# A change to a kernel

A Trainium2 kernel in Tile for eight cores. Each change is traced through the code before it is run; then its result is given, and at the end why.

## The inputs

From the reference program:

~~~python
D_MODEL = 1024
BATCH = 1
SEQ = 512
DEPTH = 2
N_HEADS_A = 8
D_COMP_A = 32
D_V_A = 2 * D_COMP_A
WIDTH_A = N_HEADS_A * D_V_A
ROPE_DIMS = D_COMP_A // 4
ROPE_THETA = 500000.0
Q_BLOCK = 128
WIDTH_B = 512
CONV_WIDTH = 31
N_GROUPS_C = 4
GROUP_C = 128
WIDTH_C = N_GROUPS_C * GROUP_C
N_BRANCH = 3
IN_WIDTH = 3 * WIDTH_A + 2 * WIDTH_B + WIDTH_C
D_FF = -(-8 * D_MODEL // (3 * 256)) * 256
EPS = 1e-6
kernel_name = 'hybrid_diffattn_conformer_fnet_gated'
_drawn_inputs = setup_float32
def setup_float32(seed: int = 0) -> dict:
    key = jax.random.key(0)
    ks = jax.random.split(key, 24)
    f32 = jnp.float32
    L, D = DEPTH, D_MODEL
    def nrm(k, shape, scale):
        return jax.random.normal(k, shape, f32) * scale
    return {
        'x': nrm(ks[0], (BATCH, SEQ, D), 1.0),
        'norm1_g': 1.0 + nrm(ks[1], (L, D), 0.02),
        'w_in': nrm(ks[2], (L, D, IN_WIDTH), D ** -0.5),
        'qnorm_g': 1.0 + nrm(ks[3], (L, D_COMP_A), 0.02),
        'knorm_g': 1.0 + nrm(ks[4], (L, D_COMP_A), 0.02),
        'lambda_q1': nrm(ks[5], (L, D_COMP_A), 0.1),
        'lambda_k1': nrm(ks[6], (L, D_COMP_A), 0.1),
        'lambda_q2': nrm(ks[7], (L, D_COMP_A), 0.1),
        'lambda_k2': nrm(ks[8], (L, D_COMP_A), 0.1),
        'subln_g': 1.0 + nrm(ks[9], (L, D_V_A), 0.02),
        'w_proj_a': nrm(ks[10], (L, WIDTH_A, D), WIDTH_A ** -0.5),
        'conv_w': nrm(ks[11], (L, CONV_WIDTH, WIDTH_B), CONV_WIDTH ** -0.5),
        'conv_b': nrm(ks[12], (L, WIDTH_B), 0.02),
        'conv_ln_g': 1.0 + nrm(ks[13], (L, WIDTH_B), 0.02),
        'conv_ln_b': nrm(ks[14], (L, WIDTH_B), 0.02),
        'w_proj_b': nrm(ks[15], (L, WIDTH_B, D), WIDTH_B ** -0.5),
        'w_proj_c': nrm(ks[16], (L, WIDTH_C, D), WIDTH_C ** -0.5),
        'w_gate': nrm(ks[17], (L, D, N_BRANCH * D), D ** -0.5),
        'b_gate': nrm(ks[18], (L, N_BRANCH * D), 0.02),
        'w_out': nrm(ks[19], (L, D, D), D ** -0.5),
        'norm2_g': 1.0 + nrm(ks[20], (L, D), 0.02),
        'w_ffn_in': nrm(ks[21], (L, D, 2 * D_FF), D ** -0.5),
        'w_ffn_out': nrm(ks[22], (L, D_FF, D), D_FF ** -0.5),
    }
def setup_float32(seed=0):
    import zlib
    import numpy as np
    out = dict(_drawn_inputs(seed))
    spreads = {}
    factors = {'qnorm_g': 4.694,
     'knorm_g': 6.361,
     'lambda_k2': 3.086,
     'subln_g': 4.676,
     'conv_b': 3.154,
     'conv_ln_g': 5.307,
     'conv_ln_b': 5.81,
     'b_gate': 8.0,
     'norm2_g': 3.223}
    for name, (base, spread) in spreads.items():
        noise = np.random.default_rng([zlib.crc32(name.encode()), seed]).standard_normal(out[name].shape)
        drawn = base * np.exp(spread * noise) if base else spread * noise
        out[name] = __import__('jax').numpy.asarray(drawn.astype(out[name].dtype))
    for name, factor in factors.items():
        out[name] = (out[name] * factor).astype(out[name].dtype)
    return out
def setup_inputs():
    return {k: jnp.asarray(v).astype(jnp.bfloat16) for k, v in setup_float32(0).items()}
~~~

## The kernel

This version passes the check below. Parts that the changes do not touch are left out, as marked.

~~~python
import math
import numpy as np
import ml_dtypes
import concourse.bass as bass
from concourse import mybir
AF = mybir.ActivationFunctionType
ALU = mybir.AluOpType
AX = mybir.AxisListType
BF = mybir.dt.bfloat16
F32 = mybir.dt.float32
I32 = mybir.dt.int32
EPS = 1e-6
E = mybir.EngineType
S = 512
NC_ = 2
T = S // NC_
NB = T // 128
DFF = 2816
FC = DFF // 8
NEWTON = 2
def input_shard_spec():
    return {}
def _consts():
# ... lines 24 to 38 left out
    C = (np.cos(an) * nrm).reshape(4, 128, 2, 256)
    Sn = (np.sin(an) * nrm).reshape(4, 128, 2, 256)
    tab = np.stack([C, Sn], axis=3)
    tab = tab.transpose(2, 1, 0, 3, 4).reshape(2, 128, 4 * 512).astype(b16)
    return cb, cf, tab
def kernel(tc, ins, outs):
    nc = tc.nc
# ... lines 46 to 52 left out
    V, A, PE, GP = nc.vector, nc.scalar, nc.tensor, nc.gpsimd
    with tc.sbuf_pool(name="w", bufs=1) as wp, tc.sbuf_pool(name="wk", bufs=2) as wk, tc.sbuf_pool(name="w1", bufs=1) as w1, \
# ... lines 55 to 57 left out
        def mm_t(shape, dt=F32):
            return pmm.tile(shape, dt, name="mm", tag="mm")
        def at_t(shape, dt=F32):
            return pat.tile(shape, dt, name="at", tag="at")
        def sm_t(shape, dt=F32):
            return psm_.tile(shape, dt, name="sm", tag="sm")
        rb = {}
        for l in range(2):
            for c in range(NC_):
                for n in ("ab", "mg", "x2", "a2"):
                    rb[n, l, c] = rb[n, 0, c] if l else wp.tile([128, 8, T], BF, name=f"r_{n}{c}")
                rb["s2", l, c] = wp.tile([128, 8, NB], F32, name=f"r_s2{l}{c}")
            rb["fr", l] = rb["fr", 0] if l else wp.tile([128, 8, 256], BF, name="r_fr")
            rb["cs", l] = wp.tile([128, 8, 8], F32, name=f"r_cs{l}")
        for c in range(NC_):
            rb["x3", c] = wp.tile([128, 8, T], BF, name=f"r_x3{c}")
            rb["s3", c] = wp.tile([128, 8, NB], F32, name=f"r_s3{c}")
        NSEM = 2 * (5 * NC_ + 2 + NC_) + 3 * NC_
        with tc.collective(replica_groups=G8, shared_outs=[t[:] for t in {id(t): t for t in rb.values()}.values()], sems=NSEM) as cc:
            sem_it = iter(cc.sems)
            def xchg(dst, src, **kw):
                sm = next(sem_it)
                inc = cc.remote_dma_broadcast_einops(dst, src, remote_sem=sm, **kw)
                cc.wait_inc(sm, inc, acquire=[dst])
            x = ins["x"]
            xts = [wk.tile([128, NB, 1024], BF, name=f"xt{i}", tag="ao") for i in range(2)]
# ... lines 84 to 86 left out
            def ld(**kw):
                hold(nc.sync.dma_start(**kw))
            gd = GP.dma_start
            W = [{}, {}]
            held = []
            def hold(dma):
                for after in held:
                    tc.add_manual_dep(dma.ins, after.ins.name, mybir.DependencyInfo(mybir.DependencyClass.Sync, mybir.DependencyReason.DATA), reason="load order")
            def load_win(l):
                w = W[l]["win"] = wp.tile([128, 8, 448], BF, name=f"win{l}", tag="win")
                wv = ins["w_in"][l].rearrange("(k p) f -> p k f", p=128)
                for i in range(5):
                    ld(out=w[:, :, 64 * i:64 * i + 64], in_=wv[:, :, bass.ds(pid * 64 + 512 * i, 64)])
                    if i == 1 and l == 0:
                        ld(out=xts[1][:], in_=xv[:, NB:2 * NB, :])
                        ld(out=rowq[:, 0:64], in_=ins["qnorm_g"].rearrange("l e -> (l e)").unsqueeze(0))
                        ld(out=rowq[:, 64:128], in_=ins["knorm_g"].rearrange("l e -> (l e)").unsqueeze(0))
                ld(out=w[:, :, 320:448], in_=wv[:, :, bass.ds((pid // 2) * 128 + 2560, 128)])
            def load_wg(l):
                w = W[l]["wg"] = wp.tile([128, 8, 384], BF, name=f"wg{l}", tag="wg")
                wv = ins["w_gate"][l].rearrange("(k p) f -> p k f", p=128)
                for b in range(3):
                    ld(out=w[:, :, 128 * b:128 * b + 128], in_=wv[:, :, bass.ds(pid * 128 + 1024 * b, 128)])
            def load_proj(l):
                w = W[l]
                w["wab"] = wp.tile([128, 8, 128], BF, name=f"wab{l}", tag="wab")
                w["wc"] = wp.tile([128, 4, 128], BF, name=f"wc{l}", tag="wc")
                ld(out=w["wab"][0:64], in_=ins["w_proj_a"][l].rearrange("(k p) f -> p k f", p=64)[:, :, own])
                ld(out=w["wab"][64:128], in_=ins["w_proj_b"][l].rearrange("(k p) f -> p k f", p=64)[:, :, own])
                ld(out=w["wc"][:], in_=ins["w_proj_c"][l].rearrange("(k p) f -> p k f", p=128)[:, :, own])
            def load_wo(l):
                w = W[l]["wo"] = wp.tile([128, 8, 128], BF, name=f"wo{l}", tag="wo")
                ld(out=w[:], in_=ins["w_out"][l].rearrange("(k p) f -> p k f", p=128)[:, :, own])
            def load_wfi(l):
                w = W[l]["wfi"] = wp.tile([128, 8, 704], BF, name=f"wfi{l}", tag="wfi")
                wv = ins["w_ffn_in"][l].rearrange("(k p) f -> p k f", p=128)
                ld(out=w[:, :, 0:FC], in_=wv[:, :, bass.ds(pid * FC, FC)])
                ld(out=w[:, :, FC:2 * FC], in_=wv[:, :, bass.ds(pid * FC + DFF, FC)])
            def load_wfo(l):
                w = W[l]["wfo"] = wp.tile([128, 3, 1024], BF, name=f"wfo{l}", tag="wfo")
                wv = ins["w_ffn_out"][l]
                ld(out=w[:, 0:2, :], in_=wv[bass.ds(pid * FC, 256), :].rearrange("(i p) f -> p i f", p=128))
                ld(out=w[0:96, 2, :], in_=wv[bass.ds(pid * FC + 256, 96), :])
            sm = wp.tile([64, 128], BF, name="smalls")
            V.memset(sm[:], 0.0)
            smg = wp.tile([8, 128], BF, name="smg")
            rowq = wp.tile([1, 128], BF, name="rowq")
            row = wk.tile([1, 384], BF, name="row", tag="l2")
            cbt = wp.tile([128, 578], BF, name="cbt")
# ... lines 136 to 143 left out
            cosd_t = wp.tile([128, 64], F32, name="cosd_t")
            ld(out=cosd_t[:], in_=cfd[:, :])
            cosd = cosd_t[:].rearrange("p (b t e) -> p b t e", b=4, t=2)
            kT = wp.tile([128, 2, 512], BF, name="kT")
            qT = wp.tile([128, 2, 512], BF, name="qT")
            GP.memset(kT[96:97, :, :], 1.0)
            vt = wp.tile([128, 4, 72], BF, name="vt")
            GP.memset(vt[:, :, 64:65], 1.0)
            gpad = wp.tile([128, 544], BF, name="gpad")
            GP.memset(gpad[:], 0.0)
            mxt = [wp.tile([128, 2 * NB, 32], BF, name=f"mxt{i}") for i in range(2)]
# ... lines 155 to 168 left out
            tab = wp.tile([128, 4, 512], BF, name="tab")
            xo_tok = wk.tile([128, 4, 128], BF, name="xo_tok", tag="l2")
# ... lines 171 to 174 left out
            load_wo(0)
            def run(g, n=10 ** 6):
                for _ in range(n):
                    if next(g, None) is None:
                        break
            def later(n, g):
                for _ in range(n):
                    yield 1
                yield from g
            def par(*gens):
                gens = list(gens)
                while gens:
                    gens = [g for g in gens if next(g, None) is not None]
            def rsqrt(v, y, n):
                u = wk.tile([128, n], F32, name=f"rs_u{n}")
                V.tensor_scalar(y.bitcast(I32), v.bitcast(I32), -0.5, float(0x5F3759DF), op0=ALU.mult, op1=ALU.add)
                yield 1
                for _ in range(NEWTON):
                    V.scalar_tensor_tensor(u[:], y, -0.5, y, op0=ALU.mult, op1=ALU.mult)
                    yield 1
                    V.tensor_tensor(u[:], u[:], v, op=ALU.mult)
                    yield 1
                    V.scalar_tensor_tensor(y, u[:], 1.5, y, op0=ALU.add, op1=ALU.mult)
                    yield 1
            def hilo(h, cols, n, scale):
                V.tensor_scalar(h[:, 0, :], cols, scale, None, op0=ALU.mult)
                yield 1
                V.scalar_tensor_tensor(h[:, 1, :], cols, scale, h[:, 0, :], op0=ALU.mult, op1=ALU.subtract)
                yield 1
            def hl_t(n):
                return wk.tile([128, 2, n], BF, name=f"hl{n}", tag=f"hl{n}")
            def spread(ps, h, b, P):
                for i in range(2):
                    PE.matmul(ps, h[:, i, b:b + 1].to_broadcast([128, P]), ident, start=(i == 0), stop=(i == 1))
            def bcast(h, n, dst):
                ps = sm_t([128, n * 128])
                for b in range(n):
                    spread(ps[:, b * 128:(b + 1) * 128], h, b, 128)
                A.activation(dst, ps[:], AF.Copy)
            warm = wk.tile([128, 1], F32, name="warm")
            V.memset(warm[:], 0.0)
            A.activation(warm[:], warm[:], AF.Exp)
            wz = wp.tile([128, 512], BF, name="wz")
            V.memset(wz[:], 0.0)
            def busy(ps, n):
                for _ in range(n):
                    PE.matmul(ps, wz[:, 0:128], wz[:], start=True, stop=True)
            psd = mm_t([128, 512])
            busy(psd[:], 8)
            psg = sm_t([128, 8], BF)
            PE.transpose(psg[:], smg[:], ident[0:8, 0:8])
            g1 = wp.tile([128, 8], F32, name="g1")
            V.tensor_copy(g1[:], psg[:])
            vxp = wp.tile([128, 4], F32, name="vxp")
            vx = wp.tile([128, 4], F32, name="vx0")
            rs0 = wp.tile([128, 4], F32, name="rs0")
            rbc0 = wp.tile([128, 512], F32, name="rbc0")
            wq_hi = w1.tile([128, 8, 128], BF, name="wq_hi")
            wq_lo = w1.tile([128, 8, 128], BF, name="wq_lo")
            w0 = W[0]["win"]
            def x_in(c):
                for h in range(2):
                    ps = at_t([128, 4, T], BF)
                    for k in range(4):
                        for b in range(NB):
                            PE.transpose(ps[:, k, b * 128:(b + 1) * 128], xts[c][:, b, (4 * h + k) * 128:(4 * h + k + 1) * 128], ident)
                    V.tensor_copy(rb["x3", c][:, 4 * h:4 * h + 4, :], ps[:])
            def x_g(c, ks):
                for k in ks:
                    A.activation(rb["x2", 0, c][:, k, :], rb["x3", c][:, k, :], AF.Copy, scale=g1[:, k:k + 1])
            def x_stat(c):
                for b in range(NB):
                    junk = wk.tile([128, 1024], BF, name="junk", tag="l1")
                    A.activation(junk[:], xts[c][:, b, :], AF.Square, accum_out=vxp[:, c * NB + b:c * NB + b + 1])
            def x_vx(c):
                V.tensor_scalar(vx[:, c * NB:(c + 1) * NB], vxp[:, c * NB:(c + 1) * NB], 1.0 / 1024, EPS, op0=ALU.mult, op1=ALU.add)
            def w_hilo(k):
                A.activation(wq_hi[:, k, :], w0[:, k, 0:128], AF.Copy, scale=g1[:, k:k + 1])
                V.scalar_tensor_tensor(wq_lo[:, k, :], w0[:, k, 0:128], g1[:, k:k + 1], wq_hi[:, k, :], op0=ALU.mult, op1=ALU.subtract)
            gqk = wp.tile([128, 2, 4, 32], F32, name="gqk")
            def gqk_in():
                prow = sm_t([128, 128])
                PE.matmul(prow[:], ones[0:1, :], rowq[:], start=True, stop=True)
                for l in range(2):
                    V.tensor_copy(gqk[:, l].rearrange("p (a b) e -> p a b e", a=2),
                                  prow[:].rearrange("p (a l e) -> p l a e", a=2, l=2)[:, l].unsqueeze(2).to_broadcast([128, 2, 2, 32]))
            smT = wp.tile([128, 64], F32, name="smT")
            smh = wp.tile([128, 64], F32, name="smh")
            nlam = wp.tile([128, 2], F32, name="nlam")
            sgt = wp.tile([128, 2, 64], F32, name="sgt")
            dgw = []
            def small_params():
                psm = sm_t([128, 64], BF)
                PE.transpose(psm[:], sm[:], ident[0:64, 0:64])
                V.tensor_copy(smT[:], psm[:])
                V.tensor_scalar(smh[:], psm[:], 0.5, None, op0=ALU.mult)
                taps = wp.tile([128, 32], BF, name="taps")
                V.tensor_copy(taps[:], smh[:, 32:64])
                V.tensor_copy(smT[0:64, 17:23], smT[64:128, 17:23])
                V.tensor_copy(smh[0:64, 17:23], smh[64:128, 17:23])
                for l in range(2):
                    d = wp.tile([128, 16, 64], BF, name=f"dgw{l}")
                    GP.tensor_tensor(d[:], eye2.unsqueeze(1).to_broadcast([128, 16, 64]),
                                    taps[:, 16 * l:16 * l + 16].unsqueeze(2).to_broadcast([128, 16, 64]), op=ALU.mult)
                    dgw.append(d)
            def lam_params():
                prow = sm_t([128, 384])
                PE.matmul(prow[:], ones[0:1, :], row[:], start=True, stop=True)
                rowb = wk.tile([128, 384], F32, name="rowb", tag="l1")
                A.activation(rowb[:], prow[:], AF.Copy)
                lamp = wk.tile([128, 2, 64], F32, name="lamp")
                rl = rowb[:, 128:384].rearrange("p (i t e) -> p i t e", i=2, t=2)
                V.tensor_tensor(lamp[:], rl[:, :, 0], rl[:, :, 1], op=ALU.mult)
                lams = wk.tile([128, 4], F32, name="lams")
                V.tensor_reduce(lams[:], lamp[:].rearrange("p i (l e) -> p (i l) e", l=2), axis=AX.X, op=ALU.add)
                lame = wk.tile([128, 4], F32, name="lame")
                A.activation(lame[:], lams[:], AF.Exp)
                V.tensor_tensor(nlam[:], lame[:, 2:4], lame[:, 0:2], op=ALU.subtract)
                for l in range(2):
                    li = 0.8 - 0.6 * math.exp(-0.3 * l)
                    V.tensor_scalar(nlam[:, l:l + 1], nlam[:, l:l + 1], -li, None, op0=ALU.add)
                    V.tensor_scalar(sgt[:, l, :], rowb[:, 64 * l:64 * l + 64], 1.0 - li, None, op0=ALU.mult)
            xo = [wk.tile([128, T], F32, name=f"xo0_{c}", tag=f"xr{c}") for c in range(NC_)]
            def x_own():
                ps = sm_t([128, 512], BF)
                for b in range(4):
                    PE.transpose(ps[:, b * 128:(b + 1) * 128], xo_tok[:, b, :], ident)
                for c in range(NC_):
                    A.activation(xo[c][:], ps[:, c * T:(c + 1) * T], AF.Copy)
            xq = [rb["x3", c][:] for c in range(NC_)]
            xin = [rb["x2", 0, c][:] for c in range(NC_)]
            vxc = [vx[:, c * NB:(c + 1) * NB] for c in range(NC_)]
            rsc = [rs0[:, c * NB:(c + 1) * NB] for c in range(NC_)]
            rbc = [rbc0[:, c * T:(c + 1) * T] for c in range(NC_)]
            xown = [xo[c][:] for c in range(NC_)]
            def qk_in(l, c):
                w, X = W[l], xq[c]
                P1 = mm_t([128, NB, 128])
                for b in range(NB):
                    for k in range(8):
                        lt = X[:, k, b * 128:(b + 1) * 128]
                        if l == 0:
                            PE.matmul(P1[:, b, :], lt, wq_hi[:, k, :], start=(k == 0), stop=False)
                            PE.matmul(P1[:, b, :], lt, wq_lo[:, k, :], start=False, stop=(k == 7))
                        else:
                            PE.matmul(P1[:, b, :], lt, w["win"][:, k, 0:128], start=(k == 0), stop=(k == 7))
                return P1
            def qk_sq(P1):
                sq = wk.tile([128, NB, 128], F32, name="qk_sq")
                A.activation(sq[:], P1[:], AF.Square)
                return sq
            def qk_chain(l, c, P1, sq, qk3):
                b0 = c * NB
                t1 = wk.tile([128, NB, 4, 32], F32, name="qk_t1")
                ra = wk.tile([128, NB, 4, 8], F32, name="ra")
                rb_ = wk.tile([128, NB, 4, 8], F32, name="rbb")
                cw = cosd[:, b0:b0 + NB]
                def rope():
                    V.tensor_tensor(ra[:], t1[:, :, :, 0:8], cw[:, :, 0].unsqueeze(2).to_broadcast([128, NB, 4, 8]), op=ALU.mult)
                    yield 1
                    V.tensor_tensor(rb_[:], t1[:, :, :, 0:8], cw[:, :, 1].unsqueeze(2).to_broadcast([128, NB, 4, 8]), op=ALU.mult)
                    yield 1
                    V.tensor_tensor(t1[:, :, :, 0:4], ra[:, :, :, 0:4], rb_[:, :, :, 4:8], op=ALU.subtract)
                    yield 1
                    V.tensor_tensor(t1[:, :, :, 4:8], ra[:, :, :, 4:8], rb_[:, :, :, 0:4], op=ALU.add)
                    yield 1
                V.tensor_tensor(t1[:], P1[:].rearrange("p b (g e) -> p b g e", g=4),
                                gqk[:, l].unsqueeze(1).to_broadcast([128, NB, 4, 32]), op=ALU.mult)
                yield 1
                ms = wk.tile([128, NB, 4], F32, name="qk_ms")
                V.tensor_reduce(ms[:], sq[:].rearrange("p b (g e) -> p b g e", g=4), axis=AX.X, op=ALU.add)
                yield 1
                r = rope()
                run(r, 1)
                V.tensor_scalar(ms[:], ms[:], 1.0 / 32, None, op0=ALU.mult)
                run(r, 1)
                V.scalar_tensor_tensor(ms[:], vxc[c].unsqueeze(2).to_broadcast([128, NB, 4]), EPS, ms[:], op0=ALU.mult, op1=ALU.add)
                run(r, 1)
                yield 1
                rq = wk.tile([128, NB * 4], F32, name="rq")
                for _ in rsqrt(ms[:].rearrange("p b g -> p (b g)"), rq[:], NB * 4):
                    run(r, 1)
                    yield 1
                qf = wk.tile([128, NB * 4, 32], F32, name="qf")
                V.tensor_tensor(qf[:], t1[:].rearrange("p b g e -> p (b g) e"), rq[:].unsqueeze(2).to_broadcast([128, NB * 4, 32]), op=ALU.mult)
                yield 1
                qfv = qf[:].rearrange("p (b g) e -> p b g e", g=4)
                A.activation(qk3[:, :, :, 0:32], qfv, AF.Copy)
                A.activation(qk3[:, :, 0:2, 64:96], qfv[:, :, 0:2], AF.Copy)
                A.activation(qk3[:, :, 2:4, 32:64], qfv[:, :, 2:4], AF.Copy)
                yield 1
                V.tensor_tensor(qk3[:, :, 0:2, 32:64], qfv[:, :, 0:2], qk3[:, :, 0:2, 0:32], op=ALU.subtract)
                V.tensor_tensor(qk3[:, :, 2:4, 64:96], qfv[:, :, 2:4], qk3[:, :, 2:4, 0:32], op=ALU.subtract)
                yield 1
            def q3_t(c):
                return wk.tile([128, NB, 4, 96], BF, name=f"qk3{c}", tag="qk3")
            def tk(c, qk3):
                for t_, dstT in ((1, kT), (0, qT)):
                    pk = at_t([128, 2, T], BF)
                    for j in range(2):
                        for b in range(NB):
                            PE.transpose(pk[0:96, j, b * 128:(b + 1) * 128], qk3[:, b, 2 * t_ + j, :], ident)
                    if t_:
                        V.tensor_copy(dstT[0:96, :, c * T:(c + 1) * T], pk[0:96])
                    else:
                        A.activation(dstT[0:96, :, c * T:(c + 1) * T], pk[0:96], AF.Copy)
            def v_in(l, c):
                w, X = W[l], xin[c]
                Pv = mm_t([128, NB, 64])
                for b in range(NB):
                    for k in range(8):
                        PE.matmul(Pv[:, b, :], X[:, k, b * 128:(b + 1) * 128], w["win"][:, k, 128:192], start=(k == 0), stop=(k == 7))
                return Pv
            def v_post(c, Pv):
                V.tensor_tensor(vt[:, c * NB:(c + 1) * NB, 0:64], Pv[:], rsc[c].unsqueeze(2).to_broadcast([128, NB, 64]), op=ALU.mult)
            def glu_pe(l, c):
                w, X = W[l], xin[c]
                P3 = mm_t([128, T])
                for k in range(8):
                    PE.matmul(P3[:], w["win"][:, k, 192:320], X[:, k, :], start=(k == 0), stop=(k == 7))
                return P3
            def glu_a(c, P3):
                sg = wk.tile([128, T], F32, name="glu_s")
                V.tensor_tensor(sg[:], P3[:], rbc[c], op=ALU.mult)
                th = wk.tile([64, T], F32, name="glu_t")
                A.activation(th[:], sg[64:128, :], AF.Tanh, scale=0.5)
                return sg, th
            def glu_b(c, sg, th):
                V.scalar_tensor_tensor(gpad[0:64, 15 + c * T:15 + (c + 1) * T], th[:], 1.0, sg[0:64, :], op0=ALU.add, op1=ALU.mult)
                A.activation(gpad[64:128, 14 + c * T:14 + (c + 1) * T], gpad[0:64, 15 + c * T:15 + (c + 1) * T], AF.Copy)
            def four_in(l, c):
                w, X, rs, b0 = W[l], xin[c], rsc[c], c * NB
                P2 = mm_t([128, NB, 128])
                for b in range(NB):
                    for k in range(8):
                        PE.matmul(P2[:, b, :], X[:, k, b * 128:(b + 1) * 128], w["win"][:, k, 320:448], start=(k == 0), stop=(k == 7))
                for b in range(NB):
                    A.activation(ft[:, b0 + b, :], P2[:, b, :], AF.Copy, scale=rs[:, b:b + 1])
            def conv(l):
                P4 = mm_t([128, T])
                for j in range(16):
                    for c in range(2):
                        PE.matmul(P4[64 * c:64 * c + 64, :], dgw[l][:, j, :], gpad[:, 2 * j + c * T:2 * j + (c + 1) * T], start=(j == 0), stop=(j == 15))
                cv = w1.tile([128, T], F32, name="cv")
                cvb = w1.tile([128, T], BF, name="cvb")
                cq = w1.tile([128, T], BF, name="cq")
                cbias = smT[:, 17 + l:18 + l]
                A.activation(cvb[:], P4[:], AF.Identity, bias=cbias)
                A.activation(cq[:], P4[:], AF.Square, bias=cbias)
                A.activation(cv[:], P4[:], AF.Identity, bias=cbias)
                return cv, cvb, cq
            def conv_stat(l, cvb, cq):
                pst = sm_t([128, NB, 2, 2])
                for b in range(NB):
                    f = slice(b * 128, b * 128 + 128)
                    PE.matmul(pst[:, b, 0, :], cvb[:, f], hsel, start=True, stop=True)
                    PE.matmul(pst[:, b, 1, :], cq[:, f], hsel, start=True, stop=True)
                cst = wk.tile([128, 8], F32, name="cst")
                li_ = V.tensor_copy(cst[:].rearrange("p (c b t) -> p c b t", c=2, b=NB), pst[:].rearrange("p b t c -> p c b t"))
                xchg(rb["cs", l][:], cst[:], repeat="R p f -> S p R f")
                held[:] = [li_]
                load_wfi(l)
                load_wfo(l)
            def fourier(l):
                P5 = mm_t([128, 512])
                for b in range(4):
                    PE.matmul(P5[:], ft[:, b, :], tab[:, b, :], start=(b == 0), stop=(b == 3))
                fab = w1.tile([128, 512], BF, name="fab")
                A.activation(fab[:], P5[:], AF.Copy)
                P6 = mm_t([128, 256])
                PE.matmul(P6[:], CcT, fab[:, 0:256], start=True, stop=False)
                PE.matmul(P6[:], nScT, fab[:, 256:512], start=False, stop=True)
                frp = wk.tile([128, 256], BF, name="frp")
                A.activation(frp[:], P6[:], AF.Copy)
                xchg(rb["fr", l][:], frp[:], repeat="R p f -> S p R f")
            def ln_chain(l):
                red = wk.tile([128, 8], F32, name="ln_red")
                V.tensor_reduce(red[:], rb["cs", l][:].rearrange("p r f -> p f r"), axis=AX.X, op=ALU.add)
                yield 1
                V.tensor_scalar(red[:], red[:], 1.0 / 512, None, op0=ALU.mult)
                yield 1
                rv = red[:].rearrange("p (b t) -> p b t", t=2)
                lv = wk.tile([128, 4], F32, name="ln_v")
                lrm = wk.tile([128, 8], F32, name="ln_m")
                V.tensor_tensor(lv[:], rv[:, :, 0], rv[:, :, 0], op=ALU.mult)
                yield 1
                V.tensor_tensor(lv[:], rv[:, :, 1], lv[:], op=ALU.subtract)
                yield 1
                V.tensor_scalar(lv[:], lv[:], 0.0, EPS, op0=ALU.max, op1=ALU.add)
                yield 1
                yield from rsqrt(lv[:], lrm[:, 0:4], 4)
                V.tensor_tensor(lrm[:, 4:8], rv[:, :, 0], lrm[:, 0:4], op=ALU.mult)
                yield 1
                yield from hilo(lnh, lrm[:], 8, 1.0)
            def ln_apply(l, cv):
                ps = sm_t([128, 2, T])
                for i in range(2):
                    for b in range(4):
                        spread(ps[64 * (b // 2):64 * (b // 2) + 64, i, (b % 2) * 128:(b % 2) * 128 + 128], lnh, 4 * i + b, 64)
                yn = w1.tile([128, T], F32, name="yn")
                V.tensor_tensor(yn[:], cv[:], ps[:, 0, :], op=ALU.mult)
                yield 1
                V.tensor_tensor(yn[:], yn[:], ps[:, 1, :], op=ALU.subtract)
                yield 1
                V.tensor_scalar(yn[:], yn[:], smh[:, 19 + l:20 + l], smh[:, 21 + l:22 + l], op0=ALU.mult, op1=ALU.add)
                yt = w1.tile([128, T], F32, name="yt")
                A.activation(yt[:], yn[:], AF.Tanh)
                yield 1
                for c in range(NC_):
                    p = slice(64 * c, 64 * c + 64)
                    V.scalar_tensor_tensor(pay_ab[c][64:128, :], yt[p, :], 1.0, yn[p, :], op0=ALU.add, op1=ALU.mult)
                    yield 1
            def attn_s(c, b, mx):
                for j in range(2):
                    pS = at_t([128, 512])
                    PE.matmul(pS[:], qT[0:96, j, (c * NB + b) * 128:(c * NB + b + 1) * 128], kT[0:96, j, :], start=True, stop=True)
                    V.tensor_reduce(mx[:, j, b:b + 1], pS[:], axis=AX.X, op=ALU.max)
            def attn_m(c, mx):
                V.tensor_scalar(mxt[c][:, :, 0], mx[:].rearrange("p j b -> p (j b)"), -1.0, None, op0=ALU.mult)
                pq = sm_t([128, 2, T], BF)
                for j in range(2):
                    for b in range(NB):
                        PE.transpose(pq[96:128, j, b * 128:(b + 1) * 128], mxt[c][:, j * NB + b, :], ident)
                V.tensor_copy(qT[96:97, :, c * T:(c + 1) * T], pq[96:97])
            def attn_e(c, j):
                pe_ = wk.tile([128, 4, T], BF, name=f"pexp{j}")
                for kp in range(2):
                    pT = at_t([128, 2, T])
                    for i in range(2):
                        kb = 2 * kp + i
                        PE.matmul(pT[:, i, :], kT[0:97, j, kb * 128:(kb + 1) * 128], qT[0:97, j, c * T:(c + 1) * T], start=True, stop=True)
                    A.activation(pe_[:, 2 * kp:2 * kp + 2, :], pT[:], AF.Exp, scale=32 ** -0.5)
                return pe_
            def attn_pv(c, j, pe_, po):
                for b in range(NB):
                    for kb in range(4):
                        PE.matmul(po[:, b, j, 0:65], pe_[:, kb, b * 128:(b + 1) * 128], vt[:, kb, 0:65], start=(kb == 0), stop=(kb == 3))
            def attn_n(l, c, po, ab_):
                rsm = wk.tile([128, NB, 2], F32, name="rsm")
                V.reciprocal(rsm[:], po[:, :, :, 64])
                yield 1
                V.tensor_scalar(rsm[:, :, 1], rsm[:, :, 1], nlam[:, l:l + 1], None, op0=ALU.mult)
                yield 1
                aa = wk.tile([128, NB, 2, 64], F32, name="aa")
                V.tensor_tensor(aa[:], po[:, :, :, 0:64], rsm[:].unsqueeze(3).to_broadcast([128, NB, 2, 64]), op=ALU.mult)
                yield 1
                a0 = wk.tile([128, NB, 64], F32, name="a0")
                V.tensor_tensor(a0[:], aa[:, :, 0], aa[:, :, 1], op=ALU.add)
                yield 1
                asq = wk.tile([128, NB, 64], F32, name="asq")
                am = wk.tile([128, NB], F32, name="am")
                for b in range(NB):
                    A.activation(asq[:, b, :], a0[:, b, :], AF.Square, accum_out=am[:, b:b + 1])
                a1 = wk.tile([128, NB, 64], F32, name="a1")
                V.tensor_tensor(a1[:], a0[:], sgt[:, l].unsqueeze(1).to_broadcast([128, NB, 64]), op=ALU.mult)
                yield 1
                V.tensor_scalar(am[:], am[:], 1.0 / 64, EPS, op0=ALU.mult, op1=ALU.add)
                yield 1
                ar = wk.tile([128, NB], F32, name="ar")
                yield from rsqrt(am[:], ar[:], NB)
                V.tensor_tensor(ab_[:], a1[:], ar[:].unsqueeze(2).to_broadcast([128, NB, 64]), op=ALU.mult)
                yield 1
            def attn_out(l, c, ab_):
                pa = sm_t([128, T], BF)
                for b in range(NB):
                    PE.transpose(pa[0:64, b * 128:(b + 1) * 128], ab_[:, b, :], ident)
                V.tensor_copy(pay_ab[c][0:64, :], pa[0:64, :])
            def send_ab(l, c):
                xchg(rb["ab", l, c][:], pay_ab[c][:], repeat="R p f -> S p R f")
            def gate_pe(l, c, br):
                P7 = mm_t([128, T])
                for k in range(8):
                    PE.matmul(P7[:], W[l]["wg"][:, k, br * 128:(br + 1) * 128], xin[c][:, k, :], start=(k == 0), stop=(k == 7))
                return P7
            def gate_post(l, c, br, P7):
                gz = wk.tile([128, T], F32, name="gz")
                V.tensor_tensor(gz[:], P7[:], rbc[c], op=ALU.mult)
                A.activation(gts[c][:, br, :], gz[:], AF.Tanh, scale=0.5, bias=smh[:, 11 + 3 * l + br:12 + 3 * l + br])
            def proj_c(l, c):
                yc = mm_t([128, T])
                for g in range(4):
                    PE.matmul(yc[:], W[l]["wc"][:, g, :], rb["fr", l][:, 2 * g + c, :], start=(g == 0), stop=(g == 3))
                return yc
            def gated(c, i, y):
                m_ = wk.tile([128, T], F32, name=f"mrg{i}")
                V.scalar_tensor_tensor(m_[:], gts[c][:, i, :], 1.0, y[:], op0=ALU.add, op1=ALU.mult)
                return m_
            def proj(l, c):
                w = W[l]
                rab = rb["ab", l, c]
                ya, yb = mm_t([128, T]), mm_t([128, T])
                for R in range(8):
                    PE.matmul(ya[:], w["wab"][0:64, R, :], rab[0:64, R, :], start=(R == 0), stop=(R == 7))
                    PE.matmul(yb[:], w["wab"][64:128, R, :], rab[64:128, R, :], start=(R == 0), stop=(R == 7))
                return ya, yb
            def merge(l, c, ya, yb, m2):
                m0 = gated(c, 0, ya)
                m1 = gated(c, 1, yb)
                V.tensor_tensor(m0[:], m0[:], m2[:], op=ALU.add)
                mgp = wk.tile([128, T], BF, name="mgp")
                V.tensor_tensor(mgp[:], m0[:], m1[:], op=ALU.add)
                xchg(rb["mg", l, c][:], mgp[:], repeat="R p f -> S p R f")
            def wout(l, c):
                P8 = mm_t([128, T])
                for R in range(8):
                    PE.matmul(P8[:], W[l]["wo"][:, R, :], rb["mg", l, c][:, R, :], start=(R == 0), stop=(R == 7))
                xo2 = wk.tile([128, T], F32, name=f"xo2_{l}{c}", tag=f"xr{c}")
                V.scalar_tensor_tensor(xo2[:], P8[:], 0.5, xown[c], op0=ALU.mult, op1=ALU.add)
                x2p = wk.tile([128, T], BF, name="x2p")
                i = A.activation(x2p[:], xo2[:], AF.Copy, scale=smT[:, 9 + l:10 + l])
                xchg(rb["x2", l, c][:], x2p[:], repeat="R p f -> S p R f")
                if l == 0 and c == 1:
                    held[:] = [i]
                    load_win(1)
                return xo2
            def stat_sq(x):
                xsq = wk.tile([128, T], BF, name="xsq")
                A.activation(xsq[:], x, AF.Square)
                return xsq
            def stat(xsq, dst):
                pst = sm_t([128, NB])
                for b in range(NB):
                    PE.matmul(pst[:, b:b + 1], xsq[:, b * 128:(b + 1) * 128], ones[:, 0:1], start=True, stop=True)
                st = wk.tile([128, NB], F32, name="st2")
                V.tensor_copy(st[:], pst[:])
                xchg(dst[:], st[:], repeat="R p f -> S p R f")
            def rstd(src, v, r, h, scale):
                V.tensor_reduce(v[:], src[:].rearrange("p r f -> p f r"), axis=AX.X, op=ALU.add)
                yield 1
                V.tensor_scalar(v[:], v[:], 1.0 / 1024, EPS, op0=ALU.mult, op1=ALU.add)
                yield 1
                yield from rsqrt(v[:], r[:], NB)
                yield from hilo(h, r[:], NB, scale)
            def vr_t(name):
                return wp.tile([128, NB], F32, name=f"v_{name}"), wp.tile([128, NB], F32, name=f"r_{name}"), hl_t(NB)
            def rstd_b(h, name):
                o = wp.tile([128, T], F32, name=f"rb_{name}")
                bcast(h, NB, o[:])
                return o
            def ffn_in(l, c, i):
                X, w = rb["x2", l, c], W[l]["wfi"]
                M = 128 if i < 2 else 96
                pg = (at_t if c else mm_t)([128, 2, T])
                for j in range(2):
                    for k in range(8):
                        o = j * FC + i * 128
                        PE.matmul(pg[0:M, j, :], w[:, k, o:o + M], X[:, k, :], start=(k == 0), stop=(k == 7))
                return pg
            def ffn_act(i, mid, pg, r2h):
                M = 128 if i < 2 else 96
                zh = wk.tile([128, T], F32, name="zh")
                V.tensor_tensor(zh[0:M], pg[0:M, 0, :], r2h[0:M, :], op=ALU.mult)
                zt = wk.tile([128, T], F32, name="zt")
                A.activation(zt[0:M], zh[0:M], AF.Tanh)
                yield 1
                V.scalar_tensor_tensor(zt[0:M], zt[0:M], 1.0, zh[0:M], op0=ALU.add, op1=ALU.mult)
                yield 1
                V.tensor_tensor(mid[0:M, i, :], zt[0:M], pg[0:M, 1, :], op=ALU.mult)
                yield 1
            def ffn_out(l, c, mid):
                w = W[l]["wfo"]
                ao = wk.tile([128, 8, T] if l == 0 else [128, NB, 8, 128], BF, name=f"ao{l}", tag="ao")
                for q in range(4):
                    pf = (mm_t, at_t)[q % 2]([128, 512])
                    j = -1
                    for i in [i for _ in range(2 - l) for i in range(3)]:
                        M = 128 if i < 2 else 96
# ... lines 642 to 659 left out
            def ffn_sum(l, c):
                l3 = mm_t([128, T])
                for R in range(8):
                    PE.matmul(l3[:], ident, rb["a2", l, c][:, R, :], start=(R == 0), stop=(R == 7))
                return l3
            def next_x(c, l3, r2h, xo2):
                l4 = wk.tile([128, T], F32, name="l4")
                V.scalar_tensor_tensor(l4[:], l3[:], 2.0, r2h[:], op0=ALU.mult, op1=ALU.mult)
                x3 = wk.tile([128, T], F32, name=f"x3o_{c}", tag=f"xr{c}")
                V.tensor_tensor(x3[:], l4[:], xo2[:], op=ALU.add)
                x3p = wk.tile([128, T], BF, name="x3p")
                i = A.activation(x3p[:], x3[:], AF.Copy, scale=smT[:, 8:9])
                xchg(rb["x3", c][:], x3p[:], repeat="R p f -> S p R f")
                if c == 1:
                    held[:] = [i]
                    load_wg(1)
                    load_proj(1)
                    load_wo(1)
                return x3
            def tok_x(c, xo2):
                xb = wk.tile([128, T], BF, name="xb")
                A.activation(xb[:], xo2[:], AF.Copy)
                px = sm_t([128, NB, 128], BF)
                for b in range(NB):
                    PE.transpose(px[:, b, :], xb[:, b * 128:(b + 1) * 128], ident)
                xk = wk.tile([128, NB, 128], F32, name=f"xtk{c}")
                A.activation(xk[:], px[:], AF.Copy)
                return xk
            def final(c, l3, r2, xk):
                fo = wk.tile([128, NB, 128], BF, name="fo")
                for b in range(NB):
                    V.scalar_tensor_tensor(fo[:, b, :], l3[:, b * 128:(b + 1) * 128], r2[:, b:b + 1], xk[:, b, :], op0=ALU.mult, op1=ALU.add)
                rfo = rb["mg", 1, c][:].rearrange("p r f -> p (r f)").rearrange("p (b r f) -> p b r f", b=NB, r=8)
                xchg(rfo, fo[:], repeat="R p b f -> S p b R f")
                nc.sync.dma_start(out=out[0, c * T:(c + 1) * T, :].rearrange("(b p) f -> p b f", p=128),
                                  in_=rfo.rearrange("p b r f -> p b (r f)"))
            lnh = wp.tile([128, 2, 8], BF, name="lnh")
            def mixers(l, gl1, four):
                mx = [wk.tile([128, 2, NB], F32, name=f"mx{c}") for c in range(2)]
                attn_s(0, 0, mx[0])
                glu_b(1, *gl1)
                attn_s(0, 1, mx[0])
                cv, cvb, cq = conv(l)
                attn_m(0, mx[0])
                conv_stat(l, cvb, cq)
                attn_s(1, 0, mx[1])
                pe0 = attn_e(0, 0)
                if four:
                    four_in(l, 1)
                po0 = ppo.tile([128, NB, 2, 72], F32, name="po", tag="po")
                attn_s(1, 1, mx[1])
                pe1 = attn_e(0, 1)
                attn_pv(0, 0, pe0, po0)
                attn_m(1, mx[1])
                attn_pv(0, 1, pe1, po0)
                pe0 = attn_e(1, 0)
                P7 = gate_pe(l, 0, 0)
                ab0 = wk.tile([128, NB, 64], BF, name="attb")
                ab1 = wk.tile([128, NB, 64], BF, name="attb")
                n0 = attn_n(l, 0, po0, ab0)
                run(n0, 4)
                pe1 = attn_e(1, 1)
                ln = ln_chain(l)
                par(n0, later(2, ln))
                attn_out(l, 0, ab0)
                po1 = ppo.tile([128, NB, 2, 72], F32, name="po", tag="po")
                attn_pv(1, 0, pe0, po1)
                attn_pv(1, 1, pe1, po1)
                n1 = attn_n(l, 1, po1, ab1)
                run(n1, 2)
                la = ln_apply(l, cv)
                run(la, 3)
                run(n1, 2)
                run(la, 1)
                send_ab(l, 0)
                fourier(l)
                run(la)
                gate_post(l, 0, 0, P7)
                for br in (1, 2):
                    P7 = gate_pe(l, 0, br)
                    run(n1, 4)
                    gate_post(l, 0, br, P7)
                run(n1)
                attn_out(l, 1, ab1)
                send_ab(l, 1)
                for br in range(3):
                    P7 = gate_pe(l, 1, br)
                    gate_post(l, 1, br, P7)
                m2 = []
                for c in range(2):
                    yc = proj_c(l, c)
                    m2.append(gated(c, 2, yc))
                return m2
            def layer_tiles():
                return (w1.tile([128, 4, 128], BF, name="ft"), [w1.tile([128, T], BF, name=f"pay_ab{c}") for c in range(NC_)],
                        [w1.tile([128, 3, T], F32, name=f"gts{c}") for c in range(NC_)])
            def second_half(l, m2):
                for c in range(2):
                    ya, yb = proj(l, c)
                    merge(l, c, ya, yb, m2[c])
                xo2 = [wout(l, c) for c in range(2)]
                vr = [vr_t(f"{l}2{c}") for c in range(2)]
                sq = [stat_sq(xo2[c][:]) for c in range(2)]
                for c in range(2):
                    stat(sq[c], rb["s2", l, c])
                mids = [wk.tile([128, 3, T], BF, name=f"mid{c}") for c in range(2)]
                par(rstd(rb["s2", l, 0], vr[0][0], vr[0][1], vr[0][2], 0.5), later(6, rstd(rb["s2", l, 1], vr[1][0], vr[1][1], vr[1][2], 0.5)))
                xk = [tok_x(c, xo2[c]) for c in range(2)] if l else None
                pg0 = ffn_in(l, 0, 0)
                r2h = [rstd_b(vr[0][2], f"{l}20")]
                pg1 = ffn_in(l, 0, 1)
                r2h.append(rstd_b(vr[1][2], f"{l}21"))
                pg2 = ffn_in(l, 0, 2)
                par(ffn_act(0, mids[0], pg0, r2h[0]), ffn_act(1, mids[0], pg1, r2h[0]), later(2, ffn_act(2, mids[0], pg2, r2h[0])))
                pg0 = ffn_in(l, 1, 0)
                a0 = ffn_act(0, mids[1], pg0, r2h[1])
                run(a0, 1)
                fo = ffn_out(l, 0, mids[0])
                run(fo, 2)
                run(a0)
                run(fo)
                pg1 = ffn_in(l, 1, 1)
                pg2 = ffn_in(l, 1, 2)
                par(ffn_act(1, mids[1], pg1, r2h[1]), later(1, ffn_act(2, mids[1], pg2, r2h[1])))
                l3 = ffn_sum(l, 0)
                return xo2, vr, r2h, mids, xk, l3
            ft, pay_ab, gts = layer_tiles()
            x_in(0)
            x_stat(0)
            x_vx(0)
            for k in range(8):
                w_hilo(k)
            x_in(1)
            x_stat(1)
            x_vx(1)
            gqk_in()
            x_g(0, range(3))
            P1 = [qk_in(0, 0)]
            sq = [qk_sq(P1[0])]
            x_g(0, range(3, 8))
            P1.append(qk_in(0, 1))
            sq.append(qk_sq(P1[1]))
            x_g(1, range(3))
            q3 = [q3_t(0), q3_t(1)]
            qc = [qk_chain(0, c, P1[c], sq[c], q3[c]) for c in range(2)]
            run(qc[0])
            x_g(1, range(3, 8))
            Pv0 = v_in(0, 0)
            h0 = hl_t(4)
            xr = rsqrt(vx[:], rs0[:], 4)
            hh = hilo(h0, rs0[:], 4, 1.0)
            par(qc[1], later(2, xr), later(9, hh))
            gl0 = glu_pe(0, 0)
            tk(0, q3[0])
            bcast(h0, 4, rbc0[:])
            g0 = glu_a(0, gl0)
            v_post(0, Pv0)
            gl1 = glu_pe(0, 1)
            g1_ = glu_a(1, gl1)
            tk(1, q3[1])
            small_params()
            glu_b(0, *g0)
            Pv1 = v_in(0, 1)
            v_post(1, Pv1)
            four_in(0, 0)
            lam_params()
            m2 = mixers(0, g1_, True)
            x_own()
            xo2, vr, r2h, mids, _, l3 = second_half(0, m2)
            x3 = [next_x(0, l3, r2h[0], xo2[0])]
            fo = ffn_out(0, 1, mids[1])
            run(fo, 2)
            stat(stat_sq(x3[0][:]), rb["s3", 0])
            run(fo)
            xq = xin = [rb["x3", c][:] for c in range(2)]
            ft, pay_ab, gts = layer_tiles()
            vr3 = [vr_t(f"3{c}") for c in range(2)]
            vxc, rsc, rbc = [v[0][:] for v in vr3], [v[1][:] for v in vr3], []
            P1 = [qk_in(1, 0)]
            sq = [qk_sq(P1[0])]
            q3 = [q3_t(0), q3_t(1)]
            gl0 = glu_pe(1, 0)
            Pv0 = v_in(1, 0)
            rc = rstd(rb["s3", 0], *vr3[0], 1.0)
            run(rc, 2)
            qc = qk_chain(1, 0, P1[0], sq[0], q3[0])
            par(rc, qc)
            rbc.append(rstd_b(vr3[0][2], "30")[:])
            l3 = ffn_sum(0, 1)
            x3.append(next_x(1, l3, r2h[1], xo2[1]))
            stat(stat_sq(x3[1][:]), rb["s3", 1])
            g0 = glu_a(0, gl0)
            v_post(0, Pv0)
            glu_b(0, *g0)
            tk(0, q3[0])
            four_in(1, 0)
            P1.append(qk_in(1, 1))
            sq.append(qk_sq(P1[1]))
            gl1 = glu_pe(1, 1)
            Pv1 = v_in(1, 1)
            rc = rstd(rb["s3", 1], *vr3[1], 1.0)
            run(rc, 2)
            qc = qk_chain(1, 1, P1[1], sq[1], q3[1])
            par(rc, qc)
            rbc.append(rstd_b(vr3[1][2], "31")[:])
            g1_ = glu_a(1, gl1)
            tk(1, q3[1])
            v_post(1, Pv1)
            xown = [x3[0][:], x3[1][:]]
# ... lines 869 to 871 left out
            fo = ffn_out(1, 1, mids[1])
            run(fo)
            l3 = ffn_sum(1, 1)
            final(1, l3, vr[1][1], xk[1])
~~~

## The check

Each version is built for the chip and then run in the instruction-level simulator with its race detector on. The run must end, and the outputs must be finite and agree with the reference within bounds. A version can fail by a data race, a semaphore race, a deadlock, NaN or inf, wrong values, a read of memory that it has not written, or a refusal by the build. The simulator fills memory that was never written with NaN and refuses most reads of bytes that still belong to an earlier tile. Tile gives a tile its slot at its first write; tiles of one tag take their slots in the order in which the code first writes them, while other ready work may be reordered; a deadlock over slots is found when the kernel is built.

## Change 1, to the kernel above

~~~diff
--- before.py
+++ after.py
@@ -410,11 +410,12 @@
                         PE.matmul(P2[:, b, :], X[:, k, b * 128:(b + 1) * 128], w["win"][:, k, 320:448], start=(k == 0), stop=(k == 7))
                 for b in range(NB):
                     A.activation(ft[:, b0 + b, :], P2[:, b, :], AF.Copy, scale=rs[:, b:b + 1])
-            def conv(l):
+            def conv(l, cvs):
                 P4 = mm_t([128, T])
                 for j in range(16):
                     for c in range(2):
                         PE.matmul(P4[64 * c:64 * c + 64, :], dgw[l][:, j, :], gpad[:, 2 * j + c * T:2 * j + (c + 1) * T], start=(j == 0), stop=(j == 15))
+                    yield 1
                 cv = w1.tile([128, T], F32, name="cv")
                 cvb = w1.tile([128, T], BF, name="cvb")
                 cq = w1.tile([128, T], BF, name="cq")
@@ -422,7 +423,7 @@
                 A.activation(cvb[:], P4[:], AF.Identity, bias=cbias)
                 A.activation(cq[:], P4[:], AF.Square, bias=cbias)
                 A.activation(cv[:], P4[:], AF.Identity, bias=cbias)
-                return cv, cvb, cq
+                cvs.append((cv, cvb, cq))
             def conv_stat(l, cvb, cq):
                 pst = sm_t([128, NB, 2, 2])
                 for b in range(NB):
@@ -484,17 +485,20 @@
                     p = slice(64 * c, 64 * c + 64)
                     V.scalar_tensor_tensor(pay_ab[c][64:128, :], yt[p, :], 1.0, yn[p, :], op0=ALU.add, op1=ALU.mult)
                     yield 1
-            def attn_s(c, b, mx):
+            def attn_s(c, b, mx, pool):
                 for j in range(2):
-                    pS = at_t([128, 512])
+                    pS = pool([128, 512])
                     PE.matmul(pS[:], qT[0:96, j, (c * NB + b) * 128:(c * NB + b + 1) * 128], kT[0:96, j, :], start=True, stop=True)
                     V.tensor_reduce(mx[:, j, b:b + 1], pS[:], axis=AX.X, op=ALU.max)
+                    yield 1
             def attn_m(c, mx):
                 V.tensor_scalar(mxt[c][:, :, 0], mx[:].rearrange("p j b -> p (j b)"), -1.0, None, op0=ALU.mult)
                 pq = sm_t([128, 2, T], BF)
                 for j in range(2):
                     for b in range(NB):
                         PE.transpose(pq[96:128, j, b * 128:(b + 1) * 128], mxt[c][:, j * NB + b, :], ident)
+                return pq
+            def attn_r(c, pq):
                 V.tensor_copy(qT[96:97, :, c * T:(c + 1) * T], pq[96:97])
             def attn_e(c, j):
                 pe_ = wk.tile([128, 4, T], BF, name=f"pexp{j}")
@@ -696,43 +700,51 @@
             lnh = wp.tile([128, 2, 8], BF, name="lnh")
             def mixers(l, gl1, four):
                 mx = [wk.tile([128, 2, NB], F32, name=f"mx{c}") for c in range(2)]
-                attn_s(0, 0, mx[0])
+                run(attn_s(0, 0, mx[0], at_t))
                 glu_b(1, *gl1)
-                attn_s(0, 1, mx[0])
-                cv, cvb, cq = conv(l)
-                attn_m(0, mx[0])
+                run(attn_s(0, 1, mx[0], at_t))
+                cvs = []
+                cg = conv(l, cvs)
+                run(cg, 9)
+                pq = attn_m(0, mx[0])
+                attn_r(0, pq)
+                run(cg)
+                cv, cvb, cq = cvs[0]
+                run(attn_s(1, 0, mx[1], at_t))
                 conv_stat(l, cvb, cq)
-                attn_s(1, 0, mx[1])
                 pe0 = attn_e(0, 0)
-                if four:
-                    four_in(l, 1)
+                s11 = attn_s(1, 1, mx[1], mm_t)
+                run(s11)
+                pe1 = attn_e(0, 1)
                 po0 = ppo.tile([128, NB, 2, 72], F32, name="po", tag="po")
-                attn_s(1, 1, mx[1])
-                pe1 = attn_e(0, 1)
                 attn_pv(0, 0, pe0, po0)
-                attn_m(1, mx[1])
+                pq = attn_m(1, mx[1])
+                attn_r(1, pq)
+                if l == 0:
+                    lam_params()
+                four_in(l, 1)
                 attn_pv(0, 1, pe1, po0)
                 pe0 = attn_e(1, 0)
-                P7 = gate_pe(l, 0, 0)
                 ab0 = wk.tile([128, NB, 64], BF, name="attb")
                 ab1 = wk.tile([128, NB, 64], BF, name="attb")
                 n0 = attn_n(l, 0, po0, ab0)
-                run(n0, 4)
+                run(n0, 5)
                 pe1 = attn_e(1, 1)
+                fourier(l)
+                P7 = gate_pe(l, 0, 0)
                 ln = ln_chain(l)
-                par(n0, later(2, ln))
+                par(n0, ln)
                 attn_out(l, 0, ab0)
                 po1 = ppo.tile([128, NB, 2, 72], F32, name="po", tag="po")
                 attn_pv(1, 0, pe0, po1)
                 attn_pv(1, 1, pe1, po1)
                 n1 = attn_n(l, 1, po1, ab1)
+                la = ln_apply(l, cv)
                 run(n1, 2)
-                la = ln_apply(l, cv)
                 run(la, 3)
-                run(n1, 2)
+                run(n1, 3)
                 run(la, 1)
                 send_ab(l, 0)
-                fourier(l)
                 run(la)
                 gate_post(l, 0, 0, P7)
                 for br in (1, 2):
@@ -802,27 +814,26 @@
             x_g(1, range(3))
             q3 = [q3_t(0), q3_t(1)]
             qc = [qk_chain(0, c, P1[c], sq[c], q3[c]) for c in range(2)]
-            run(qc[0])
+            run(qc[0], 7)
+            par(qc[0], qc[1])
             x_g(1, range(3, 8))
             Pv0 = v_in(0, 0)
             h0 = hl_t(4)
-            xr = rsqrt(vx[:], rs0[:], 4)
-            hh = hilo(h0, rs0[:], 4, 1.0)
-            par(qc[1], later(2, xr), later(9, hh))
             gl0 = glu_pe(0, 0)
             tk(0, q3[0])
+            run(rsqrt(vx[:], rs0[:], 4))
+            run(hilo(h0, rs0[:], 4, 1.0))
             bcast(h0, 4, rbc0[:])
+            tk(1, q3[1])
+            small_params()
             g0 = glu_a(0, gl0)
             v_post(0, Pv0)
             gl1 = glu_pe(0, 1)
             g1_ = glu_a(1, gl1)
-            tk(1, q3[1])
-            small_params()
             glu_b(0, *g0)
             Pv1 = v_in(0, 1)
             v_post(1, Pv1)
             four_in(0, 0)
-            lam_params()
             m2 = mixers(0, g1_, True)
             x_own()
             xo2, vr, r2h, mids, _, l3 = second_half(0, m2)
~~~

### Trace

1. The diff in order.
 - `conv` becomes a generator: it yields after each of 16 taps and appends `(cv, cvb, cq)` to `cvs`. It touches tag `mm` and the `w1` tiles.
 - `attn_s` takes a pool function and yields per `j`; it touches `at` or `mm`.
 - `attn_m` returns `pq` (tag `sm`); the new `attn_r` does the copy into `qT[96:97]`.
 - `mixers`: `conv` is split 9 and 7 taps around `attn_m(0)`. `conv_stat` goes after `attn_s(1, 0)`, and scores (1,1) use `mm`. `lam_params` and `four_in(l, 1)` come after `attn_r(1)`, `fourier` comes before gate and `send_ab`, and generator counts change.
 - Start-up: the `qk_chain` pair is interleaved; `rsqrt`/`hilo` run after `tk(0)`; `tk(1)` and `small_params` come earlier; `lam_params` is removed.

2. Do the generators run to their end? `run(cg, 9)` performs nine `next` calls, so taps j=0..8. The second `run(cg)` does j=9 (its tenth `next`) through j=15, and the seventeenth `next` resumes after the last yield, runs the three activations and `cvs.append`, then ends; `next(g, None)` gives None and the loop breaks. `cvs[0]` exists when read. `attn_s` yields after j=0 and j=1; every call, `s11` included, is wrapped in an unlimited `run`, so both reductions execute and all of `mx[:, j, b]` is written.

3. Does splitting the group harm P4? At j=0, `start` is set for c=0 on partitions 0-63 and c=1 on 64-127. Those are separate quadrants, and the Trainium skill's PSUM page says a clearing matmul affects only its bank and the quadrants it writes. Between j=8 and j=9 the PE runs four transposes into `pq[96:128]`. `pq` is a separate live tile from `sm_t`, and PSUM tiles are padded to whole banks, so its flag clearing cannot reach P4's bank. Taps 9..15 accumulate onto bits set by taps 0..8. `start` is true only at j=0, `stop` only at 15.

4. Can a slot wait close a cycle while P4 is open? Between the halves only `attn_m(0)` and `attn_r(0)` appear. They use one `sm` tile, fed by `mx[0]`, which earlier `attn_s` calls completed through `at`. The copy `V.tensor_copy(qT[96:97...` needs nothing from `conv`. P4 is then drained by three ACT reads before any further `mm` tile. No cycle appears.

5. Does moving `attn_s(1, 1)` to `mm` overfill that tag? Order in `mixers` is now P4, pS(j=0), pS(j=1), P2 of `four_in`, P5, P6, P7. Each pS is [128,512] fp32, 2048 bytes, one bank, as `psd = mm_t([128, 512])` already is. Each is freed by its own `tensor_reduce` before the next needs a drain. P2 is freed by its two activations, P5 by `fab`, P6 by `frp`. P7 is then held alone through `attn_out` and `ln_apply`, which take `sm` tiles, until `gate_post(l, 0, 0, P7)`; no later `mm` tile is written before that. The older order held P7 while P5 and P6 were needed, so pressure falls.

6. Who writes row 96 of `qT` before it is read? `attn_r(0, pq)` precedes `attn_e(0, 0)` and `attn_e(0, 1)`. `attn_r(1, pq)` follows both `attn_s(1, 0)` and `s11`, so `mx[1]` is full, and precedes `attn_e(1, 0)`. Nothing reads row 96 early: the score matmuls use `qT[0:96]`. Operands of `attn_r` are unchanged: a VectorE copy with one PSUM input.

7. Is `lam_params` late for its readers? It writes `nlam` and `sgt`. The readers are `attn_n` at its second step and at `a1`, first reached in `run(n0, 5)`, after the call. The `if l == 0` run writes both layers. `row` sits in tag `l2` longer; with `bufs=2` the two printed tiles of the tag are `row` and `xo_tok`, and `x_own` reads the latter after `mixers`. `rowb` uses `l1`, whose `junk` tiles have been finished by then. No other `l1` or `l2` tile is written in between in the printed lines. `prow` takes `sm` after `pq` is drained.

8. Is `ft` complete before `fourier`? The matmuls read `ft[:, b, :]` for b=0..3. `four_in(l, 0)` writes 0 and 1, before `mixers` in both layers; `four_in(l, 1)` writes 2 and 3, now unconditionally before `fourier`. For layer 1 the `mixers` call lies in lines left out, so the old `four` value is not visible. If `ft` 2 and 3 were written there already, the repeat gives the same bytes from `xin[1]` and `rsc[1]`, both ready after the second `par(rc, qc)`.

9. Do exchange order and semaphores hold? Each `xchg` takes `next(sem_it)`; the sequence is traced identically on all eight cores. The order becomes cs, fr, ab0, ab1. The number of calls is unchanged, so `NSEM` holds and each semaphore still serves one exchange. The fr send needs only `ft`, `tab` and constants, and no core must receive ab0 first.

10. Could the earlier layer-1 fr broadcast overwrite `rb["fr", 0]` while a peer still reads it? The buffer is shared by both layers. The sender's `ft` needs `rsc[1]`, from `rb["s3", 1]`, received from every core. A peer sends that only after `x3` for c=1, which includes `xo2[1]`, the mg exchange, and hence `gated(1, 2, yc)` after `proj_c(0, 1)`. The c=0 read precedes it on PE, whose matmuls complete in program order by the skill's TensorE page. So every read is finished first.

11. Generator counts in attention: `run(n0, 5)` stops after `a1`; the rest runs in `par(n0, ln)`, which ends both, so `lnh` is written before `ln_apply`. It reads `rb["cs", l]`, whose exchange is issued by `conv_stat` earlier. `n1` gets 2, 3, 4, 4, then an unlimited `run`, so `ab1` is complete before `attn_out(l, 1, ab1)`. `la` runs 3 and 1, where the fourth step writes `pay_ab[0][64:128]` before `send_ab(l, 0)`; the lower half comes from `attn_out(l, 0, ab0)`. `pay_ab[1]` is finished by `run(la)` and `attn_out(l, 1, ab1)`.

12. Does the start-up interleave exceed two slots? Chains 0 and 1 each take one tile of `qk_t1`, `ra`, `rbb`, `qk_ms`, `rq`, `rs_u8`, `qf`; `wk` has two. Rope's four steps finish by the first `rsqrt` yield, inside the chain itself. `vx` for c=1 comes from `x_vx(1)` earlier. Both P1 tiles are read before `Pv0` and `gl0` need slots in code order.

13. Are `rs0`, `rbc0` and the small parameters ready? `rsqrt` writes `rs0`, `hilo` writes `h0`, `bcast` writes `rbc0`, all before `glu_a` and `v_post`. `small_params` precedes `conv`. `tk(1, q3[1])` follows the full `par`. `h0` is allocated before it is used.

14. `conv_stat` after `attn_s(1, 0)`: `held[:] = [li_]` makes weight loads wait for the cst copy. That copy depends on `cvb`, `cq` and PE, not on those loads, so no cycle forms.

15. Weighing: no fault was found. The riskiest new access is the layer-1 fr broadcast into the shared buffer, closed by the s3 dependence through `four_in`'s `scale=rs[:, b:b + 1]`. Remaining doubt lies in unprinted pool depths and the left-out layer-1 call. The forecast is a pass.

Verdict before the run: it passes the check (chance of passing: 89 in 100).

### Result

The version passed the check.

## Why change 1 passed

A near version deadlocked:

~~~text
concourse.bass_interp.DeadlockException: Deadlock detected!
Tile sm_723 (needed by I-724, InstMatmult from kernel.py::282) is waiting for a slot of tag 'sm' (without tag= or offset=, a tile's tag is its name) of pool 'sm' (bufs=1); all of that tag's slots are held by sm_718.
If the tiles on a line above must be live at the same time, raise bufs= for their tag or give some of them another tag.
Core 0, ins I-726, InstActivation from kernel.py::284 deadlocked waiting for instruction I-724, InstMatmult from kernel.py::282 to complete in instruction I-726
[cut]
~~~

From that version to this one:

~~~diff
--- before.py
+++ after.py
@@ -720,7 +720,7 @@
                 attn_pv(0, 0, pe0, po0)
                 pq = attn_m(1, mx[1])
+                attn_r(1, pq)
                 if l == 0:
                     lam_params()
-                attn_r(1, pq)
                 four_in(l, 1)
                 attn_pv(0, 1, pe1, po0)
~~~

The place most easily broken is the pair `pq = attn_m(1, mx[1])` and `lam_params()`. `attn_m` now returns its `sm` tile undrained; only `V.tensor_copy(qT[96:97, :, c * T:(c + 1) * T], pq[96:97])` in `attn_r` reads it last and lets the slot go. `lam_params` opens with `prow = sm_t([128, 384])`, and the message gives the tag `sm` one slot (`bufs=1`).

In this version `attn_r(1, pq)` stands before `if l == 0:`, so the copy of `pq` depends on nothing behind it, the slot is freed, and `prow` takes it.

The near version called `attn_r(1, pq)` after `lam_params()`. There sm_723 is needed by I-724, a matmul, while sm_718 holds the slot; I-726, an activation, waits for I-724. That fits `prow`, its matmul, and `A.activation(rowb[:], prow[:], AF.Copy)`, with sm_718 likely `pq`. The release of `pq` then comes later in code order, on VectorE, than `lam_params`' own vector instructions, which need `rowb`; that those close the ring is likely, since the message is cut.

The rule comes from the message and the code: with one slot, the last read of a tile must not be held behind work that needs the tag's next tile. In the kernel before the change `attn_m` made the copy itself.

On a chip. No chip run of this version is shown, and a pass in the simulator leaves that open.

The trace in hindsight. The forecast was right. Step 7 decided it with "`prow` takes `sm` after `pq` is drained", though it did not say that the tag has a single slot or that the order of `attn_r` and `lam_params` carries the case. Step 8's claim that the earlier calls wrote `ft` 0 and 1 and the later one 2 and 3 holds. Step 11's "stops after `a1`" holds: the fifth yield of `attn_n` follows that multiplication. Step 7 leaned on unseen users of `l1` and `l2`, step 8 on the left-out layer-1 call, and step 5 on the depth of the `mm` pool, which is not printed; the two slots of step 12 are printed, in `tc.sbuf_pool(name="wk", bufs=2)`. The pass settles those doubts for the build and the simulator only.

To carry over. When a helper is split so that it returns a PSUM tile still to be read, check that the read which frees it is written before any call that takes another tile of the same tag, and count that tag's slots.
